# A change to a kernel

A Trainium2 kernel in raw Bass. Each change is traced through the code before it is run; then its result is given, and at the end why.

## The inputs

From the reference program:

~~~python
D_MODEL = 1024
BATCH = 1
SEQ = 512
DEPTH = 1
CTX_LEN = 256
GRID_W = 64
D_MIX = D_MODEL
D_ATTN = D_MIX // 2
D_CONV = D_MIX - D_ATTN
HEAD_DIM = 64
N_Q_HEADS = D_ATTN // HEAD_DIM
N_KV_HEADS = 2
GROUP = N_Q_HEADS // N_KV_HEADS
ROPE_AXIS_DIM = HEAD_DIM // 2
ROPE_THETA = 10000.0
Q_BLOCK = 128
CONV_WIDTH = 31
CONV_PAD = (CONV_WIDTH - 1) // 2
EPS = 1e-6
Q_LO, Q_HI = 0, D_ATTN
K_LO, K_HI = Q_HI, Q_HI + N_KV_HEADS * HEAD_DIM
V_LO, V_HI = K_HI, K_HI + N_KV_HEADS * HEAD_DIM
ZA_LO, ZA_HI = V_HI, V_HI + D_ATTN
GLU_LO, GLU_HI = ZA_HI, ZA_HI + 2 * D_CONV
ZC_LO, ZC_HI = GLU_HI, GLU_HI + D_CONV
D_IN = ZC_HI
DEPTH_2 = 2
BLOCK_Q = 128
LN_EPS = 1e-5
N_SB_HEADS = D_MODEL // (2 * HEAD_DIM)
N_DSA_HEADS = D_MODEL // (2 * HEAD_DIM)
N_IDX_HEADS = 4
IDX_DIM = 64
DSA_TOPK_MAX = 256
N_DIFF_HEADS = D_MODEL // (2 * HEAD_DIM)
DIFF_DIM = HEAD_DIM
D_FF = ((-(-8 * D_MODEL // 3)) + 255) // 256 * 256
SB_W = N_SB_HEADS * HEAD_DIM
DSA_W = N_DSA_HEADS * HEAD_DIM
def setup_inputs(seed=0):
    out = dict(first_inputs(seed))
    for name, value in second_inputs(seed + 1).items():
        if name != "x":
            out[name + "_2"] = value
    return out
def setup_inputs(seed=0):
    import zlib
    import numpy as np
    out = dict(_drawn_inputs(seed))
    spreads = {}
    factors = {'ctx': 3.462,
     'b_mod': 3.222,
     'norm_w': 3.027,
     'q_norm_w': 8.0,
     'k_norm_w': 8.0,
     'conv_b': 7.337,
     'conv_ln_w': 4.039,
     'conv_ln_b': 8.0,
     'b_pw': 6.151,
     'b_mod_2': 3.605,
     'lam_q1_2': 5.914,
     'lam_k1_2': 4.616,
     'lam_q2_2': 4.326,
     'lam_k2_2': 8.0,
     'subln_g_2': 23.225}
    for name, (base, spread) in spreads.items():
        noise = np.random.default_rng([zlib.crc32(name.encode()), seed]).standard_normal(out[name].shape)
        drawn = base * np.exp(spread * noise) if base else spread * noise
        out[name] = jnp.asarray(drawn.astype(out[name].dtype))
    for name, factor in factors.items():
        out[name] = (out[name] * factor).astype(out[name].dtype)
    return out
~~~

## The kernel

This version passes the check below. Parts that the changes do not touch are left out, as marked.

~~~python
from contextlib import ExitStack
import numpy as np
import concourse.bass as bass
from concourse import mybir
ALU = mybir.AluOpType
ACT = mybir.ActivationFunctionType
AX = mybir.AxisListType
F32 = mybir.dt.float32
F32R = mybir.dt.float32r
BF16 = mybir.dt.bfloat16
I32 = mybir.dt.int32
P = 128
SEQ, CTX, D = 512, 256, 1024
TT, CT, KT = SEQ // P, CTX // P, D // P
HD = 64
NH, NKV = 8, 2
# ... lines 17 to 29 stand in the diff
PAD = (TAPS - 1) // 2
EPS = 1e-6
VC, VCC, VC2, VBM, VNW, VCB, VLW, VLB, VBP = 0, 8, 16, 24, 48, 56, 60, 64, 68
NV1 = 72
VBM2 = NV1
NV2 = 96
VLMG, VLMB, VLFG, VLFB = 168, 184, 200, 216
NV3 = 64
VCW = NV1 + NV2 + NV3
NCOL = VCW + 4 * TAPS
N_GLU, N_Q, N_KV, N_ZA, N_ZC, N_PW, N_WO = (0, 5), 2, 4, 7, 9, 11, 13
EVEN, FF = 2500, 2816
SBQ, SBK, SBV, DSQ, DSK, DSV, IXQ, IXK, IXW = 0, 512, 1024, 1536, 2048, 2112, 2176, 2432, 2496
TOPK_AT = {(2, 1): range(4, 5), (2, 2): range(5, 9), (3, 0): range(9, 10), (3, 1): range(10, 14), (3, 2): range(14, 20),
           (4, 0): range(20, 21), (4, 1): range(21, 23)}
TOPK_SB = (23, 26, 30, 33, 37, 40, 44, 48, 48)
SB_BANK = (7, 4, 7, 3, 7, 7, 7, 7)
EVEN_COLS = ((2048, 452), (1536, 512), (0, 512), (512, 512), (1024, 512))
TOPK = 128
LOG_EXP = "natural_log_exp_and_others"
BIG = -1e30
LOWEST = -3.0e38
# ... lines 52 to 63 left out
TURN_AT = {2: 4, 4: 5, 6: 6, 8: 7, 9: 8, 10: 9}
# ... lines 65 to 109 left out
def program(nc, t, out):
    ctx = ExitStack()
    with ctx:
# ... lines 113 to 119 left out
        uH = sb("uH", [P, KT, SEQ], F32R)
        uL = sb("uL", [P, KT, SEQ], F32R)
# ... lines 122 to 145 left out
        ps = ctx.enter_context(nc.psum_tensor("ps", [P, 8, 512], F32))
        acc, X, modp = ps[:, 0:4, :], ps[:, 4:7, :], ps[:, 7, :]
        wT = [[w[:, s, :].rearrange("p (k n) -> p k n", k=KT) for s in range(2)] for w in (wraw, whi, wlo)]
# ... lines 149 to 152 left out
        oTp = [X[:, 0, :], X[:, 1, :], X[:, 2, :], modp[:, :]]
# ... lines 154 to 166 left out
        m_landed = [sem("m_landed0"), sem("m_landed1")]
# ... lines 168 to 171 left out
        tick_done, mrow_rd, msum_rd, modT, mod_rd = sem("tick_done"), sem("mrow_rd"), sem("msum_rd"), sem("modT"), sem("mod_rd")
# ... lines 173 to 190 left out
        aoT, ao_hi, ao_lo = sem("aoT"), sem("ao_hi"), sem("ao_lo")
# ... lines 192 to 279 left out
        def cut(w, c0, n=WCOL):
# ... lines 281 to 327 left out
        def use_of(n):
            if n < N_DN[0]:
                return n
            return N_DN[0] + (n - N_DN[0]) // 3 if n < N_ODD else (n - 8 if n < N_DN[1] else A_DN[1] + (n - N_DN[1]) // 3)
# ... lines 332 to 340 left out
        odd_base = {(use_of(N_ODD) - d) % 2: acc_count(use_of(N_ODD) - d) for d in (1, 2)}
# ... lines 342 to 346 left out
            for tt in tts:
                eng.wait_ge(acc_read[tt % 2], even_base[tt % 2] + 2 * p + tt // 2 + 1)
        def head_scaled(eng, h):
            if h < POOL_HEADS:
                eng.wait_ge(fo_rd, h + 1)
            else:
                eng.wait_ge(fo_last, h + 1 - POOL_HEADS)
        def slot_full(eng, n):
            eng.wait_ge(w_landed[n % 2], landed(n))
        def acc_gone(eng, a):
            counted = a // 2 + 1 - (1 if a > N_PW + 1 else 0)
            eng.wait_ge(acc_read[a % 2], 2 * counted)
        def square(L, x):
            return sqd[:, x] if L % 2 else sqs[:, x]
        def spare(L, i):
            return spd[:, (4, 7, 5, 6)[i]] if L % 2 else sqs[:, KT + i]
        key_bank = X[:, 0:2, :].rearrange("p a n -> p (a n)")[:, 0:768]
        def msum_at(g):
            return sum(8 if q in G_DVE else 11 for q in range(G_POOL, g))
        def msum_after(k):
            g, kp = divmod(k, 4)
            return msum_at(g) + (2 * kp + 2 if g in G_DVE else 3 * kp + 2)
# ... lines 369 to 375 stand in the diff
        biasB = last_raw[:, 0:D]
        gain_diag = last_raw[:, D:2 * D].rearrange("p (k n) -> p k n", k=KT)
        gain_rows = tmp[0:96, :, :].rearrange("p a n -> p (a n)")
        gain_split = uL[0:96, 0:2, :].rearrange("p a n -> p (a n)")
        mean_split = wlo[0:96, NCH % 2, 0:SEQ]
        sum_all, sq_all = spd[:, 2], spd[:, 3]
        last_sq, last_var, last_root = nmx[:, 0:4], nmx[:, 4:8], nmx[:, 8:12]
        def last_bank(i):
            pb = (A_DN[1] + 3) % 2
            return (2 - 2 * pb, 3 - 2 * pb, 6, 7, 2 * pb, 2 * pb + 1, 4, 5)[i]
        block = ctx.enter_context(nc.Block())
        @block.sync
        def _(sp):
            def load_chunk(n):
                if n >= 2:
                    sp.wait_ge(lo_done, n - 1)
                src = sources[n]
                if halved(n):
                    for c, part in src:
                        w = part.shape[2]
                        sp.dma_start(wide[0][n % 2][:, :, w * c:w * c + w], part).then_inc(w_landed[n % 2], 16)
                    return
                dst = wT4[0] if n in N_POINT else (wide[0] if N_PW <= n < NC1 else wT[0])
                sp.dma_start(dst[n % 2][:, 0:src.shape[1], 0:src.shape[2]], src).then_inc(w_landed[n % 2], 16)
            def load_tick(g, kp):
                k = 4 * g + kp
# ... lines 402 to 408 left out
                sp.dma_start(tick_slot(k), src[256 * kp:256 * kp + 256, c0:c0 + GW]
                             .rearrange("(k p) n -> p k n", p=P)).then_inc(m_first[k % 4] if g < 4 else m_landed[k % 2], 16)
# ... lines 411 to 422 left out
            for kp in range(4):
                load_tick(0, kp)
            sp.dma_start(ctok[:, :, :], t["ctx"][0].rearrange("(t p) n -> p t n", p=P)).then_inc(ctx_in, 16)
            load_chunk(0)
            for g in range(1, 4):
                for kp in range(4):
                    load_tick(g, kp)
# ... lines 430 to 438 left out
            for n in range(N_UP[0]):
                load_chunk(n + 2)
                for g_, kps in TICK_LOADS.get(n - NC1, ()) if n >= N_PW else [(group_of(n), ticks_of(n))]:
                    for kp in kps:
                        load_tick(g_, kp)
            def up_loads(l):
                def tick_load(i, kp):
                    sp.wait_ge(msum_rd, 11 * i + msum_after(4 * G_LOOP + kp - 2))
                    sp.dma_start(mraw[:, kp % 2], t["w_mod_2"][1][256 * kp:256 * kp + 256, bass.ds(i * GW, GW)]
                                 .rearrange("(k p) n -> p k n", p=P)).then_inc(m_landed[kp % 2], 16)
                with sp.Fori(0, 10) as i:
                    for e, w in ((0, "w_gate_2"), (1, "w_up_2")):
                        p = (N_UP[l] + e) % 2
                        sp.wait_ge(lo_done, 2 * i + (N_UP[l] + e + 1))
                        sp.dma_start(wT[0][p], t[w][l][:, bass.ds(i * WCOL + WCOL, WCOL)]
                                     .rearrange("(k p) n -> p k n", p=P)).then_inc(w_landed[p], 16)
                        if l == 0:
                            for kp in (2 * e, 2 * e + 1):
                                tick_load(i, kp)
                for e in range(2):
                    load_chunk(N_DN[l] + e)
                    if l == 0:
                        for kp in (2 * e, 2 * e + 1):
                            load_tick(G_LOOP + 10, kp)
            up_loads(0)
            for n in range(N_DN[0], N_UP[1]):
                load_chunk(n + 2)
                if n - N_DN[0] in (1, 2):
                    for kp in (0, 1) if n == N_DN[0] + 1 else (2, 3):
                        load_tick(29, kp)
# ... lines 469 to 474 left out
            for n in range(N_DN[1], NCH - 2):
                load_chunk(n + 2)
                if n == N_DN[1] + 3:
                    sp.wait_ge(mod_rd, 30)
# ... lines 479 to 488 left out
        def _(pool):
# ... lines 490 to 510 left out
            def sum_tick(kp, slot, before, i=None):
                def at(v):
                    return v if i is None else 11 * i + v
                w, v = mraw[:, slot], before + (0, 2, 5, 8)[kp]
                g.tensor_tensor(w, w, cpad[:, 2 * kp:2 * kp + 2, 2:3].to_broadcast([P, 2, GW]), ALU.mult).then_inc(msum_rd, 1)
                pool.wait_ge(msum_rd, at(v + 1))
                if kp == 0:
                    g.tensor_tensor(msum[:], w[:, 0], w[:, 1], ALU.add).then_inc(msum_rd, 1)
                    pool.wait_ge(msum_rd, at(v + 2))
                else:
                    for kk in range(2):
                        g.tensor_tensor(msum[:], msum[:], w[:, kk], ALU.add).then_inc(msum_rd, 1)
                        pool.wait_ge(msum_rd, at(v + 2 + kk))
            pool.wait_ge(consts, 3)
            pool.wait_ge(sin_rd, 2)
            acc_gone(pool, NC1 - 1)
            for i in range(4):
                half, e = (slice(HD, P), 0) if i % 2 == 0 else (slice(0, HD), 1)
                link(g.memset((izH, izL)[i // 2][half, e].bitcast(F32), 0.0))
            link(g.memset(negtri[:], -1.0))
            g.affine_select(out=negtri[:], in_=negtri[:], compare_op=ALU.is_ge, fill=0.0, base=0,
                            pattern=[[-1, P]], channel_multiplier=1)
            g.memset(negone[:], -1.0)
            link(g.memset(smask[:], 0.0))
# ... lines 535 to 545 stand in the diff
                g.tensor_tensor(q[0], q[0], q[1], ALU.add)
                link(g.tensor_tensor(q[2], q[2], q[3], ALU.add))
                link(g.tensor_tensor(q[0], q[0], q[2], ALU.add))
                acc_tile(pool, a - 1, 0)
                acc_tile(pool, a - 1, 1)
                link(g.tensor_tensor(d, xT[:, 4], xT[:, 5], ALU.add))
                pool.wait_ge(ln_sq, 8 * L + 6)
                link(g.tensor_tensor(q[4], q[4], q[5], ALU.add))
                link(g.tensor_tensor(q[0], q[0], q[4], ALU.add))
                acc_tile(pool, a, 0)
                g.tensor_tensor(d, d, xT[:, 6], ALU.add).then_inc(ln_pair, 1)
                pool.wait_ge(ln_sq, 8 * L + 7)
                g.tensor_tensor(q[0], q[0], q[6], ALU.add).then_inc(ln_six, 1)
            far_half(0, use_of(NC1 + 13))
            with pool.Fori(0, 11) as i:
                for kp in range(4):
                    pool.wait_ge(m_landed[kp % 2], 32 * i + 16 * (2 * (G_LOOP - 4) + kp // 2 + 1))
                    if kp == 0:
                        pool.wait_ge(modT, i + G_LOOP)
                    sum_tick(kp, kp % 2, msum_at(G_LOOP), i)
            def turn_pair(r):
                odd_out(pool, PAIR_PIECE[r], range(4))
# ... lines 568 to 596 left out
            far_half(2, use_of(N_ODD + 15))
            far_half(3, A_DN[1] + 3)
        @block.tensor
        def _(pe):
# ... lines 601 to 611 left out
            def tick(g, kp):
                if g >= G_POOL:
                    return
                k = 4 * g + kp
                if g < 4:
                    pe.wait_ge(m_first[k % 4], 16 * (g + 1))
                else:
                    pe.wait_ge(m_landed[k % 2], 16 * ((k - 16) // 2 + 1))
                if kp == 0 and g >= 5 and g != 8:
                    pe.wait_ge(mod_rd, min(g, 8))
                for kk in range(2):
                    for j in range(4):
                        last = mm(sums_bank(g)[32 * j:32 * j + 32, 0:P], cpad[:, 2 * kp + kk, :],
                                  tick_slot(k)[:, kk, j * P:j * P + P],
                                  start=(kp == 0 and kk == 0), stop=(kp == 3 and kk == 1))
                last.then_inc(tick_done, 1)
            def add_partitions(out_):
                for j in range(4):
                    last = mm(out_[:, j:j + 1], msum[:, j * P:j * P + P], ones1, start=True, stop=True)
                last.then_inc(modT, 1)
            def turn_group(g):
                if g < G_POOL:
                    pe.wait_ge(mrow_rd, g + 1)
                    tr(sums_bank(g)[:, P:2 * P], mrow[:], ident[:]).then_inc(modT, 1)
                else:
                    pe.wait_ge(msum_rd, msum_at(g + 1))
                    pe.wait_ge(mod_rd, g)
# ... lines 639 to 658 left out
            def ticks(g, kps=range(4)):
                for kp in kps:
                    tick(g, kp)
# ... lines 662 to 686 left out
            def product(n, a, nk, u0, xh, xl, w_hi, w_lo, turn=None, k0=0, first=True, done=True, ready=u_lo, near=None, ends=None, mid=None):
                pe.wait_ge(lo_done, n + 1)
                if a - 2 in (N_PW, N_PW + 1):
                    pe.wait_ge(u_tmp, U_CV + 2 * (a - 2 - N_PW) + 2)
                elif a >= 2 and first:
                    acc_gone(pe, a - 2)
                steps = [(m, k) for m in range(2) for k in range(nk)]
                if u0 is not None:
                    steps = [(m, k) for k in range(nk) for m in range(2)]
                for i, (m, k) in enumerate(steps):
                    o = acc[:, 2 * (a % 2) + m, :]
                    if i == nk and turn is not None:
                        turn_group(turn)
                    if i == nk and mid is not None:
                        mid()
                    if i == nk and near is not None:
                        near_mean(near)
                    if n == 0 and m == 0:
                        between(k)
                    if u0 is not None and m == 0:
                        pe.wait_ge(ready, u0 + k + 1)
                    h, l = w_hi[n % 2][:, k, m * P:m * P + P], w_lo[n % 2][:, k, m * P:m * P + P]
                    mm(o, h, xh[:, k0 + k], start=(first and k == 0), stop=False)
                    mm(o, h, xl[:, k0 + k], start=False, stop=False)
                    last = mm(o, l, xh[:, k0 + k], start=False, stop=(done and k == nk - 1))
                    if i == nk - 1 and ends is not None:
                        last.then_inc(half_done, 1)
                last.then_inc(chunk_done, 1)
            def by_token(o, n, nt, xh, xl, ncol=WCOL, turn=None, u0=None):
# ... lines 716 to 718 left out
                for i, (tt, k) in enumerate(steps):
                    if i == KT and turn is not None:
                        turn_group(turn)
# ... lines 722 to 731 left out
            whi_v, wlo_v = wT[1], wT[2]
# ... lines 733 to 740 left out
            def query_job(j):
# ... lines 742 to 744 left out
                if j >= 2:
                    pe.wait_ge(mod_rd, 7 + j)
# ... lines 747 to 759 left out
            for n in range(N_PW):
                turn = TURN_AT.get(n)
                if N_Q <= n <= N_KV:
# ... lines 763 to 768 left out
                    by_token(pair[n % 2], n, TT, uH, uL, turn=turn).then_inc(chunk_done, 1)
                else:
                    product(n, n, KT, U_U if n == 0 else None, uH, uL, wT[1], wT[2], turn, mid=middle(n))
                for f in CTX_TILES.get(n, ()):
                    input_tile(f)
                for kp in ticks_of(n)[-2:]:
                    tick(group_of(n), kp)
# ... lines 776 to 795 left out
            def turn(i):
# ... lines 797 to 804 left out
            def values(i):
                h, qt = item(i)
                o = X[:, 2, :] if h % 2 == 0 else modp[:, :]
# ... lines 808 to 819 left out
            for i in range(NS):
                turn(i)
# ... lines 822 to 839 left out
            def out_half(n):
# ... lines 841 to 844 left out
                for i, (m, k) in enumerate(steps):
# ... lines 846 to 851 left out
                    mm(o, h_[:, k, ms], uL[:, x], start=False, stop=False)
# ... lines 853 to 877 left out
            def even_half(n):
# ... lines 879 to 885 left out
                for s_ in range(16):
# ... lines 887 to 894 left out
                    last = mm(o, uL[:, kk, xs], h_[:, k, 0:w_], start=False, stop=(kk == KT - 1))
# ... lines 896 to 918 left out
                mm(o, q_h, izH[:, h % 2, w], start=True, stop=False)
                mm(o, q_h, izL[:, h % 2, w], start=False, stop=False)
                mm(o, q_l, izH[:, h % 2, w], start=False, stop=True).then_inc(ixs_rd, 1)
            project(24)
            acc_gone(pe, NC1 - 1)
            acc_gone(pe, NC1 - 2)
            turn_group(10)
            project(28)
            pe.wait_ge(rp_rd, 1)
            pe.wait_ge(ixq_rd, 1)
            for j in range(3):
                index_job(j)
            project(8)
            pe.wait_ge(ix_lo, 3)
            for i in range(12):
                index_scores(i)
                project(1)
            turn_group(11)
            project(64)
            turn_group(12)
            project(8)
            def sb_job(j):
# ... lines 941 to 946 stand in the diff
                    last = tr(ps[:, SB_BANK[j], tt * P:tt * P + P], T0[:, tt, c0:c0 + P], ident[:])
                last.then_inc(jobT, 1)
            def region(h):
                return ps[:, 4 - 4 * (h % 2):7 - 4 * (h % 2), :].rearrange("p b n -> p (b n)")
            def sb_scores(h):
                z, sl, e = region(h), 4 * ((h // 2) % 2), h % 2
                pe.wait_ge(job_lo, 2 * (h // 2) + 2)
                if h >= 2:
                    pe.wait_ge(zero_rd, 8)
                    pe.wait_ge(wgt_rd, h - 1)
                for kt in range(4):
                    w = SEQ - kt * P
                    o = z[:, ZOFF[kt]:ZOFF[kt] + w]
                    ks, qs = slice(kt * P, kt * P + P), slice(kt * P, SEQ)
                    mm(o, uH[:, sl + 1 + e, ks], uH[:, sl, qs], start=(kt != 3), stop=False, skip_group_check=True)
                    mm(o, uH[:, sl + 1 + e, ks], uL[:, sl, qs], start=False, stop=False, skip_group_check=True)
                    mm(o, uL[:, sl + 1 + e, ks], uH[:, sl, qs], start=False, stop=False, skip_group_check=True)
                    last = mm(o[:, 0:P], identB[:], smask[:], start=False, stop=True, skip_group_check=True)
                last.then_inc(z_rd, 1)
            def sb_suffix(h):
                z, s_ = region(h), spt[:, h % 2]
                pe.wait_ge(sp_rd, h + 1)
                for kt in range(4):
                    for k2 in range(kt, 4):
                        w = SEQ - k2 * P
                        o0 = ZOFF[kt] + (k2 - kt) * P
                        last = mm(z[:, o0:o0 + w], negtri[:] if k2 == kt else negone[:], s_[:, ZOFF[k2]:ZOFF[k2] + w],
                                  start=False, stop=True, skip_group_check=True)
                last.then_inc(arg_rd, 1)
            def sb_values(h):
                pe.wait_ge(wgt_rd, h + 1)
                if h >= 1:
                    pe.wait_ge(so_rd, h)
                for q in range(TT):
                    for kt in range(q + 1):
                        o0 = ZOFF[kt] + (q - kt) * P
                        last = mm(ps[:, 3, q * HD:q * HD + HD], spt[:, h % 2, o0:o0 + P],
                                  T0[:, kt, SBV + h * HD:SBV + h * HD + HD], start=(kt == 0), stop=(kt == q))
                last.then_inc(sv_rd, 1)
            def dsa_job(j):
# ... lines 987 to 995 stand in the diff
                    last = tr(ps[:, 7 if j < 10 else 3, tt * P:tt * P + P], src, ident[:])
                last.then_inc(jobT, 1)
            pe.wait_ge(ixr_rd, 12)
            sb_job(0)
            project(1)
            sb_job(1)
            project(8)
            pe.wait_ge(zero_rd, 4)
            sb_scores(0)
            project(7)
            sb_job(2)
            even_out(pe, 4, range(3))
            sb_scores(1)
            even_out(pe, 4, (3,))
            sb_job(3)
            for h in range(NH):
                sb_suffix(h)
                if h in (1, 3):
                    sb_job(h + 3)
                if h == 5:
                    dsa_job(8)
                if h >= 1:
# ... lines 1018 to 1020 left out
                if h in SB_TURN:
                    pe.wait_ge(job_lo, h + 4)
                    turn_group(SB_TURN[h])
# ... lines 1024 to 1027 left out
            def dsa_scores(i):
# ... lines 1029 to 1035 left out
                q_h, q_l = uH[:, sl, q * P:q * P + P], uL[:, sl, q * P:q * P + P]
                k_h, k_l = uH[:, 1 + h % 2, 0:w], uL[:, 1 + h % 2, 0:w]
# ... lines 1038 to 1064 left out
            for i in range(NS):
# ... lines 1066 to 1072 left out
                if i in DSA_TURN:
                    pe.wait_ge(job_lo, 10 + sum(at < i for at in DSA_JOB))
                    turn_group(DSA_TURN[i])
            dsa_values(NS - 1)
            def mixer_out(l, src):
                for k in range(KT):
                    if k >= 3:
                        pe.wait_ge(ao_lo, 8 * l + k - 2)
# ... lines 1081 to 1111 left out
                    return last
                pe.wait_ge(ln_pair, 4)
                pe.wait_ge(ln_sh, 4)
                mm(X[:, 0, :], onesD[:], spare(3, 0), start=True, stop=False)
                acc_tile(pe, a, 1)
                mm(X[:, 0, :], onesD[:], xT[:, 7], start=False, stop=True).then_inc(ln_mean, 1)
                pe.wait_ge(fin_sum, 1)
                column(sum_all, 4)
                pe.wait_ge(fin_sum, 2)
                column(sq_all, 0).then_inc(ln_var, 1)
                token_tiles(4, 4)
                pe.wait_ge(fin_ml, 1)
                for i in range(4):
                    less_mean(i)
                token_tiles(5, 4)
                less_mean(4)
                token_tiles(6, 4)
                less_mean(5)
                pe.wait_ge(ln_v, 4)
                token_tiles(7, 4)
                less_mean(6)
                less_mean(7)
# ... lines 1134 to 1141 stand in the diff
            mixer_out(0, T0)
            out_product(0, 0, NC1 + 10)
            def feed_forward(l):
                n0, a0 = N_UP[l], use_of(N_UP[l])
                with pe.Fori(0, 11) as i:
                    for e in range(2):
                        p = (n0 + e) % 2
                        pa = (a0 + e) % 2
                        pe.wait_ge(lo_done, 2 * i + (n0 + e + 1))
                        pe.wait_ge(acc_read[pa], 2 * i + acc_count(a0 + e - 2))
                        w_ = [[wT[j][p][:, :, m * P:m * P + P] for m in range(2)] for j in (1, 2)]
                        o = [acc[:, 2 * pa + m, :] for m in range(2)]
                        for k in range(KT if e == 0 else 0):
                            if k == KT // 2 and l == 0:
                                pe.wait_ge(msum_rd, 11 * i + msum_at(G_LOOP))
                                pe.wait_ge(mod_rd, i + G_LOOP - 1)
                                add_partitions(modp)
                            pe.wait_ge(u_hi, U_LN[2 * l] + k + 1)
                            for m in range(2):
                                mm(o[m], w_[0][m][:, k], uH[:, k], start=(k == 0), stop=False)
                                mm(o[m], w_[1][m][:, k], uH[:, k], start=False, stop=False)
                            pe.wait_ge(u_lo, U_LN[2 * l] + k + 1)
                            for m in range(2):
                                last = mm(o[m], w_[0][m][:, k], uL[:, k], start=False, stop=(k == KT - 1))
                        for s_ in range(2 * KT if e else 0):
                            m, k = divmod(s_, KT)
                            mm(o[m], w_[0][m][:, k], uH[:, k], start=(k == 0), stop=False)
                            mm(o[m], w_[0][m][:, k], uL[:, k], start=False, stop=False)
# ... lines 1170 to 1173 left out
                for j in range(4):
                    a = A_DN[l] + j
                    for c in range(3):
# ... lines 1177 to 1184 left out
                        product(n, a, min(8, 22 - 8 * c), None, hH, hL, wT[1], wT[2], 29 if (l, j, c) == (0, 2, 1) else None, 8 * c, c == 0, c == 2,
# ... lines 1186 to 1192 left out
            def odd_half(n):
# ... lines 1194 to 1196 left out
                if n == N_ODD:
                    acc_gone(pe, use_of(N_ODD) - 1)
                    acc_gone(pe, use_of(N_ODD) - 2)
                for k in range(4 if p == 0 else 0):
# ... lines 1201 to 1207 left out
                    for tt in range(TT):
                        xs = slice(tt * P, tt * P + P)
                        last = mm(acc[:, tt, :], uL[:, kk, xs], h_[:, k], start=False, stop=(kk == KT - 1))
# ... lines 1211 to 1215 left out
                for s_ in range(16 if p else 0):
# ... lines 1217 to 1222 left out
                    last = mm(o, uL[:, kk, xs], h_[:, k], start=False, stop=(kk == KT - 1))
# ... lines 1224 to 1291 left out
            pe.wait_ge(mod_rd, 30)
# ... lines 1293 to 1315 left out
            acc_gone(pe, use_of(N_ODD + 11))
            acc_gone(pe, use_of(N_ODD + 10))
# ... lines 1318 to 1321 left out
        def _(act):
# ... lines 1323 to 1340 left out
            def copy_group(g):
# ... lines 1342 to 1344 left out
                if g >= 1:
                    act.wait_ge(modT, g)
# ... lines 1347 to 1381 left out
            for n in range(N_PW):
# ... lines 1383 to 1416 left out
                for f in CTX_TILES.get(n, ()):
# ... lines 1418 to 1615 left out
            def out_steps(L, n0):
                for j in range(4):
                    if j == 3:
                        nc.scalar.preload_act_table_set(LOG_EXP)
                        squares(L, use_of(n0 + 3), (4, 5, 6, 7))
# ... lines 1621 to 1624 left out
                    if j == 1:
                        squares(L, use_of(n0 + 3), range(4))
# ... lines 1627 to 1656 left out
            def feed_forward(l):
                n0, a0 = N_UP[l], use_of(N_UP[l])
# ... lines 1659 to 1792 left out
        def _(dve):
# ... lines 1794 to 1803 left out
            def group_columns(g):
                dve.wait_ge(modT, g + 1)
                if g < 6:
                    c = 4 * FIRST_GROUPS[g]
                    o, b = mod1[:, c:c + 4, :], cols[:, VBM + c:VBM + c + 4]
                    src = sums_bank(g)[:, P:2 * P].rearrange("p (j r) -> p j r", r=32)[:, :, 0:2]
                    V.tensor_tensor(o, src, b.unsqueeze(2).to_broadcast([P, 4, 2]), ALU.add).then_inc(mod_rd, 1)
                else:
                    b = 4 * (g - 6)
                    src = sums_bank(g)[:, P:2 * P].rearrange("p (j r) -> p j r", r=32)[:, :, 2] if g < G_POOL else added(g)
                    V.tensor_tensor(mod2[:, b:b + 4], src, cols[:, VBM2 + b:VBM2 + b + 4], ALU.add).then_inc(mod_rd, 1)
# ... lines 1815 to 1827 left out
            def scales(half):
                for g in (2 * half, 2 * half + 1):
                    group_columns(g)
                dve.wait_ge(mod_rd, 2 * half + 2)
# ... lines 1832 to 1844 left out
            for i in range(8):
                if i == 4:
                    low(3, uL[:, 3], uH[:, 3])
                    scales(1)
                modulate(i)
                if i >= 1 and i != 4:
                    low(i - 1, uL[:, i - 1], uH[:, i - 1])
            low(7, uL[:, 7], uH[:, 7])
# ... lines 1853 to 1906 left out
            for n in range(N_PW):
# ... lines 1908 to 1910 left out
                if n == 10:
                    group_columns(9)
                    query_low(0)
                    query_low(1)
                if n in (2, 4):
                    group_columns(3 + n // 2)
# ... lines 1917 to 1941 left out
                for f in CTX_TILES.get(n, ()):
# ... lines 1943 to 1950 left out
                if n in TAPS_AT:
# ... lines 1952 to 1955 left out
                    for q in range(tapped, tapped + TAPS_AT[n]):
                        tap(q)
                        if n in COLUMNS_AT and q == tapped + (0 if n == 5 else TAPS_AT[n] // 2):
                            group_columns(COLUMNS_AT[n])
# ... lines 1960 to 1966 left out
            def head_out(h):
                dve.wait_ge(pv_rd, 8 * (h // 2) + 7 + h % 2)
                o = X[:, 2, :] if h % 2 == 0 else modp[:, :]
# ... lines 1970 to 2005 left out
            for j in range(2):
                low(U_AT + j, uL[:, j], uH[:, j])
# ... lines 2008 to 2010 left out
            low(U_AT + 2, uL[:, 2], uH[:, 2])
            centred(1)
            low(U_AT + 3, uL[:, 3], uH[:, 3])
# ... lines 2014 to 2017 left out
            def rope_angles():
# ... lines 2019 to 2025 left out
                for i, (turn, shift) in enumerate(((0.25, float(np.pi / 2)), (0.0, 0.0))):
                    link(V.tensor_scalar(kk, ang, float(1 / (2 * np.pi)), turn, ALU.mult, ALU.add))
# ... lines 2028 to 2037 left out
            def sum_step(g_, kt):
                if kt == 0:
                    dve.wait_ge(modT, g_)
                k = 4 * g_ + kt // 2
                dve.wait_ge(m_landed[k % 2], 16 * ((k - 16) // 2 + 1))
                w, c = mraw[:, k % 2, kt % 2, :], cpad[:, kt, 2:3]
                if kt == 0:
                    V.tensor_scalar(msum[:], w, c, None, ALU.mult).then_inc(msum_rd, 1)
                else:
                    dve.wait_ge(msum_rd, msum_at(g_) + kt)
                    V.scalar_tensor_tensor(msum[:], w, c, msum[:], ALU.mult, ALU.add).then_inc(msum_rd, 1)
            def sum_group(g_):
                for kt in range(KT):
                    sum_step(g_, kt)
# ... lines 2052 to 2066 left out
            def turned_low(x):
                low(U_B2 + x, uL[:, x], uH[:, x])
            dve.wait_ge(chunk_done, N_PW + 1)
            for kt in range(4):
                sum_step(10, kt)
# ... lines 2072 to 2076 left out
            low(U_CV, uL[:, 4], uH[:, 4])
            dve.wait_ge(out_tile, 1)
            convolved(2)
            low(U_CV + 1, uL[:, 5], uH[:, 5])
            dve.wait_ge(chunk_done, N_PW + 3)
            convolved(3)
            low(U_CV + 2, uL[:, 6], uH[:, 6])
            low(U_CV + 3, uL[:, 7], uH[:, 7])
            split_low(N_PW + 4)
            rope_angles()
            dve.wait_ge(mod_rd, 10)
# ... lines 2088 to 2094 left out
            for kt in range(4, KT):
                sum_step(10, kt)
# ... lines 2097 to 2208 left out
            def topks(p, at):
                for r_ in TOPK_AT.get((p, at), ()):
                    topk(r_)
            for p in range(4):
# ... lines 2213 to 2223 left out
                if p == 0:
                    group_columns(10)
                    for kt in range(4):
                        sum_step(11, kt)
# ... lines 2228 to 2234 left out
                if p == 2:
                    group_columns(11)
                    for kt in range(4):
                        sum_step(12, kt)
# ... lines 2239 to 2244 left out
                if p == 0:
                    for kt in range(4, KT):
                        sum_step(11, kt)
# ... lines 2248 to 2256 left out
                if p == 2:
                    turn_rest()
                    for kt in range(4, KT):
                        sum_step(12, kt)
                if p == 3:
                    group_columns(12)
# ... lines 2263 to 2265 left out
            def job_low(j, sl, bank, keys):
                dve.wait_ge(job_hi, j + 1)
                if keys:
                    V.tensor_tensor(uL[0:HD, sl + 1], ps[0:HD, bank, :], uH[0:HD, sl + 1].bitcast(F32), ALU.subtract)
                    V.tensor_tensor(uL[HD:P, sl + 2], ps[HD:P, bank, :], uH[HD:P, sl + 2].bitcast(F32),
                                    ALU.subtract).then_inc(job_lo, 1)
                else:
                    V.scalar_tensor_tensor(uL[:, sl], ps[:, bank, :], 0.125, uH[:, sl].bitcast(F32),
# ... lines 2274 to 2282 left out
                V.scalar_tensor_tensor(spt[:, h % 2], region(h), 0.0, zw[:, h % 2], ALU.max, ALU.add).then_inc(sp_rd, 1)
            def sb_out(h):
                dve.wait_ge(sv_rd, h + 1)
                V.tensor_copy(T0[:, :, h * HD:h * HD + HD], ps[:, 3, 0:256].rearrange("p (t d) -> p t d", t=4))\
                    .then_inc(so_rd, 1)
            sb_low(0)
            sb_low(1)
            even_tile_out(4, 1)
            topks(4, 1)
            sb_max(0)
            even_tile_out(4, 3)
            sb_low(2)
            sb_low(3)
            split_low(NC1 + 11)
            for h in range(NH):
                steps = range(TOPK_SB[h], TOPK_SB[h + 1])
                if h + 1 < NH:
                    sb_max(h + 1)
                if h in (1, 3):
                    sb_low(h + 3)
                if h == 5:
                    job_low(8, 0, 7, True)
# ... lines 2305 to 2312 stand in the diff
                        topk(steps[kt])
                if h in (1, 3):
                    sb_low(h + 4)
                if h == 5:
                    job_low(9, 0, 7, False)
                if h < 7:
                    topk(steps[-1])
            def dsa_low(p):
                job_low(9 + p, 4 * (p % 2), 3, False)
            def dsa_max(i):
                w = (i % 4 + 1) * P
                dve.wait_ge(ds_rd, i + 1)
                V.tensor_reduce(nmx[:, i:i + 1], ps[:, 4 + i % 3, 0:w], AX.X, ALU.max, negate=True).then_inc(dmx_rd, 1)
            def dsa_move(i):
                w = (i % 4 + 1) * P
                dve.wait_ge(dt_rd, i + 1)
                if i >= 2:
                    dve.wait_ge(dpv_rd, i - 1)
                V.tensor_copy(ptdT[:, i % 2, 0:w], ps[:, i % 2, 0:w]).then_inc(dpt_rd[i % 2], 1)
            def dsa_out(h):
                dve.wait_ge(dpv_rd, 4 * h + 4)
                link(V.reciprocal(rinv[:, 4 * h:4 * h + 4], rsum[:, 4 * h:4 * h + 4]))
                V.tensor_tensor(T0[:, :, 512 + h * HD:512 + h * HD + HD],
                                ps[:, 2 + 5 * (h % 2), 0:256].rearrange("p (t d) -> p t d", t=4),
                                rinv[:, 4 * h:4 * h + 4].unsqueeze(2).to_broadcast([P, 4, HD]), ALU.mult).then_inc(do_rd, 1)
            dsa_max(0)
            dsa_max(1)
            sb_out(NH - 1)
            for i in range(NS):
                if i % 2 == 0:
                    dsa_move(i)
                if i in DSA_JOB:
                    dsa_low(DSA_JOB[i])
                if i + 2 < NS:
                    dsa_max(i + 2)
                if i >= 4 and i % 4 == 1:
# ... lines 2349 to 2361 stand in the diff
                    dve.wait_ge(ao_hi, 8 * l + k + 1)
                    if l:
                        dve.wait_ge(subg_rd, 1)
                        V.scalar_tensor_tensor(uL[:, k], X[:, k % 3, :], subg[:, 0:1], uH[:, k].bitcast(F32),
                                               ALU.mult, ALU.subtract).then_inc(ao_lo, 1)
                    else:
                        V.tensor_tensor(uL[:, k], X[:, k % 3, :], uH[:, k].bitcast(F32), ALU.subtract).then_inc(ao_lo, 1)
            def fold(L):
                l = L // 2
                gain = cols[:, (VLMG, VLFG)[L % 2] + 8 * l:(VLMG, VLFG)[L % 2] + 8 * l + 8]
                bias = cols[:, (VLMB, VLFB)[L % 2] + 8 * l:(VLMB, VLFB)[L % 2] + 8 * l + 8]
                f = [fcol[:, L, i] for i in range(4)]
                if L < 3:
                    sc_, sh = (mod(l, 4), mod(l, 3)) if L % 2 == 0 else (mod(1, 1), mod(1, 0))
                    link(V.scalar_tensor_tensor(f[0], sc_, 1.0, gain, ALU.add, ALU.mult))
                    link(V.scalar_tensor_tensor(f[1], sc_, 1.0, bias, ALU.add, ALU.mult))
                    link(V.tensor_tensor(f[1], f[1], sh, ALU.add))
                a = ALPHA if L < 3 else 1.0
                link(V.tensor_scalar(f[2], gain, a, None, ALU.mult))
                link(V.tensor_scalar(f[3], bias, a, None, ALU.mult))
            def add_out(L, n, j, a):
                if j < 3:
# ... lines 2384 to 2396 left out
                link(V.tensor_tensor(spare(L, 2), xT[:, 2], xT[:, 3], ALU.add))
                V.tensor_tensor(spare(L, 3), spare(L, 3), spare(L, 2), ALU.add).then_inc(ln_pre, 1)
            def shift(L):
                dve.wait_ge(ln_m4, L + 1)
                for x in (4, 5, 0, 1, 2, 3, 6, 7):
                    last = V.scalar_tensor_tensor(xT[:, x], X[:, 0, :], -2.0, xT[:, x], ALU.mult, ALU.add)
                    if x < 4:
                        last.then_inc(ln_d, 1)
                last.then_inc(ln_sh, 1)
                dve.wait_ge(ln_sh, L + 1)
            def out_steps(L, l, n0):
                dve.wait_ge(ax_rd, 8 * (L + 1))
                link(V.tensor_scalar(g1p[:, L], mod(l, 2), 1.0, None, ALU.add))
                for j in range(4):
                    n = n0 + j
                    if j == 2:
                        shift(L)
                    if j == 3:
                        dve.wait_ge(mod_rd, 16 if L == 0 else 30)
                        fold(L)
                    add_out(L, n, j, use_of(n))
                    if j == 1:
# ... lines 2419 to 2426 stand in the diff
                def centred(x):
                    V.tensor_tensor(xT[:, x], xT[:, x], X[:, 0, :], ALU.subtract).then_inc(ln_t, 1)
                def low_part(x):
                    i = U_LN[L] + x
                    dve.wait_ge(u_hi, i + 1)
                    V.scalar_tensor_tensor(uL[:, x], tmp[:, i % 2], fcol[:, L, 1, x:x + 1], uH[:, x].bitcast(F32),
                                           ALU.add, ALU.subtract).then_inc(u_lo, 1)
                dve.wait_ge(ln_row, L + 1)
                dve.wait_ge(ln_var, L + 1)
                V.tensor_tensor(var, X[:, 1, :], sq, ALU.subtract).then_inc(ln_v, 1)
                for x in range(3):
                    centred(x)
                dve.wait_ge(ln_rs, 2 * L + 2)
                for x in range(8):
                    i = U_LN[L] + x
                    dve.wait_ge(u_lo, i - 1)
                    dve.wait_ge(ln_t, 16 * L + x + 1)
                    V.scalar_tensor_tensor(tmp[:, i % 2], xT[:, x], fcol[:, L, 0, x:x + 1], R,
                                           ALU.mult, ALU.mult).then_inc(u_tmp, 1)
                    if x:
                        low_part(x - 1)
                        if x + 2 < 8:
# ... lines 2449 to 2475 left out
            def feed_forward(l):
                n0, a0 = N_UP[l], use_of(N_UP[l])
                L = 2 * l + 1
                if l == 0:
                    dve.wait_ge(mod_rd, 17)
                    V.tensor_scalar(g1p[:, 1, 0:4], mod(0, 5)[:, 0:4], 1.0, None, ALU.add).then_inc(h_lo, 1)
                with dve.Fori(0, 11) as i:
                    if l == 0:
                        dve.wait_ge(modT, i + G_LOOP)
                        V.tensor_tensor(mod2[:, bass.ds(4 * i + 4 * (G_LOOP - 7), 4)], modp[:, 0:4],
                                        cols[:, bass.ds(4 * i + (VBM2 + 4 * (G_LOOP - 7)), 4)], ALU.add).then_inc(mod_rd, 1)
# ... lines 2487 to 2500 left out
                if l == 0:
                    group_columns(G_LOOP + 10)
                    dve.wait_ge(h_lo, 1)
                    dve.wait_ge(mod_rd, G_LOOP)
# ... lines 2505 to 2508 left out
                for j in range(4):
                    for c in range(3):
# ... lines 2511 to 2513 left out
                        if j == 3 and c == 1:
                            dve.wait_ge(mod_rd, 30)
                            if l == 0:
                                fold(L)
                        if l == 0 and (j, c) in ((1, 0), (1, 1)):
                            for kt in range(4 * c, 4 * c + 4):
                                sum_step(29, kt)
                        if l == 0 and (j, c) == (2, 2):
                            group_columns(29)
# ... lines 2523 to 2709 left out
~~~

## The check

Each version is built for the chip and then run in the instruction-level simulator with its race detector on. The run must end, and the outputs must be finite and agree with the reference within bounds. A version can fail by a data race, a semaphore race, a deadlock, NaN or inf, wrong values, a read of memory that it has not written, or a refusal by the build. The simulator fills memory that was never written with NaN and refuses most reads of bytes that still belong to an earlier tile.

## Change 1, to the kernel above

~~~diff
--- before.py
+++ after.py
@@ -17,13 +17,12 @@
 WCOL = 256
 GW = 512
 TAPS = 31
-SB_TURN = {4: 13}
-DSA_TURN = {11: 14, 23: 15}
+SB_TURN = {0: 13, 2: 14, 4: 15}
+DSA_TURN = {6: 16}
 DSA_JOB = {2: 1, 8: 2, 14: 3}
-OUT_TURN = {0: 16}
 TICK_LOADS = {-6: [(10, (0, 1))], -4: [(10, (2, 3))], 0: [(11, (0, 1))], 1: [(11, (2, 3))], 3: [(12, (0, 1))], 4: [(12, (2, 3))],
               9: [(13, (0, 1, 2, 3))], 10: [(g, (0, 1, 2, 3)) for g in (14, 15, 16)], 11: [(17, (0, 1, 2, 3))]}
-G_DVE = (*range(10, 18), 29)
+G_DVE = (10, 11, 12, 17, 29)
 G_LOOP = 18
 CTX_TILES = {0: range(16, 19), 1: range(19, 22), 2: range(22, 24)}
 G_POOL = 10
@@ -369,7 +368,7 @@
         def tick_slot(k):
             return mfirst[:, k % 4] if k < 16 else mraw[:, k % 2]
         def added(g):
-            return ps[:, 3, 256:260] if 14 <= g <= 15 else modp[:, 0:4]
+            return ps[:, 3, 256:260] if g == 16 else modp[:, 0:4]
         def sums_bank(g):
             return acc[:, g, :] if g < 4 else (X[:, 2, :] if g == 8 else modp)
         last_raw = mraw[:, :, :, :].rearrange("p a b n -> p (a b n)")
@@ -535,11 +534,19 @@
             g.affine_select(out=smask[:], in_=smask[:], compare_op=ALU.is_gt, fill=BIG, base=0,
                             pattern=[[1, P]], channel_multiplier=-1).then_inc(rp_rd, 1)
             pool.wait_ge(rp_rd, 1)
+            def early_group(g_):
+                pool.wait_ge(modT, g_)
+                for kp in range(4):
+                    pool.wait_ge(m_landed[kp % 2], 16 * (2 * (g_ - 4) + kp // 2 + 1))
+                    sum_tick(kp, kp % 2, msum_at(g_))
+            early_group(13)
             for i in range(8):
                 w, sl, e = (uH, uL)[i // 2 % 2], i // 4, i % 2
                 half = slice(HD, P) if e == 0 else slice(0, HD)
                 pool.wait_ge(chunk_done, NC1 + 9 + sl)
                 g.memset(w[half, 4 * sl + 1 + e].bitcast(F32), 0.0).then_inc(zero_rd, 1)
+            for g_ in (14, 15, 16):
+                early_group(g_)
             def far_half(L, a):
                 q, d = [square(L, x) for x in range(7)], spare(L, 0)
                 pool.wait_ge(ln_sq, 8 * L + 4)
@@ -941,6 +948,8 @@
                 c0 = (SBQ, SBK)[j % 2] + (j // 2) * P
                 if j == 0:
                     pe.wait_ge(mod_rd, 13)
+                if j in (4, 6):
+                    pe.wait_ge(mod_rd, 12 + j // 2)
                 if j >= 2:
                     pe.wait_ge(job_lo, j)
                 for tt in range(TT):
@@ -987,9 +996,7 @@
                 pe.wait_ge(job_lo, j)
                 if j >= 8:
                     pe.wait_ge(dq_rd, TT)
-                    pe.wait_ge(mod_rd, 14)
-                if j >= 10:
-                    pe.wait_ge(mod_rd, 14 if j < 12 else 15)
+                    pe.wait_ge(mod_rd, 16 if j < 11 else 17)
                 for tt in range(TT):
                     src = kdd[:, tt].rearrange("p e d -> p (e d)") if j == 8 else \
                         T0[:, tt, DSQ + (j - 9) * P:DSQ + (j - 9) * P + P]
@@ -1134,8 +1141,7 @@
             def out_product(L, l, n0):
                 for j in range(4):
                     n = n0 + j
-                    turn = OUT_TURN.get(j) if l == 0 else None
-                    product(n, use_of(n), KT, 8 * l if not j else None, uH, uL, wT[1], wT[2], turn, ready=ao_lo,
+                    product(n, use_of(n), KT, 8 * l if not j else None, uH, uL, wT[1], wT[2], ready=ao_lo,
                             near=L if j == 2 else None, ends=L if j == 3 else None)
                 moments(L, use_of(n0 + 3))
             pe.wait_ge(do_rd, NH)
@@ -2305,8 +2311,6 @@
                 if h >= 1:
                     sb_out(h - 1)
                 for kt in range(4):
-                    if h < 4 and kt % 2 == 0:
-                        sum_step(13, 2 * h + kt // 2)
                     if kt == 1 and h in SB_TURN:
                         group_columns(SB_TURN[h])
                     if kt < len(steps) - 1:
@@ -2349,13 +2353,6 @@
                     dsa_out(i // 4 - 1)
                 if i - 1 in DSA_TURN:
                     group_columns(DSA_TURN[i - 1])
-                if i < 8:
-                    sum_step(14, i)
-                if 13 <= i < 21:
-                    sum_step(15, i - 13)
-                if i >= 25:
-                    sum_step(16, i - 25)
-            sum_step(16, 7)
             dsa_out(NH - 1)
             def mixer_low(l, ks=range(KT)):
                 for k in ks:
@@ -2419,8 +2416,7 @@
                         near_sum(L, use_of(n0 + 3))
                     if j < 3:
                         split_low(n + 2)
-                    if l == 0 and j in OUT_TURN:
-                        group_columns(OUT_TURN[j])
+                    if l == 0 and j == 0:
                         sum_group(17)
             def norm(L, n):
                 sq, var, R = spare(L, 3), spare(L, 2), X[:, 2, :]
~~~

### Trace

1. Hunks in order.
- `SB_TURN` becomes {0:13, 2:14, 4:15}, `DSA_TURN` {6:16}, `OUT_TURN` goes, and `G_DVE` loses 13 to 16. This moves `msum_at`, `msum_after` and counts on `msum_rd` from group 13 on.
- `added(g)`: group 16 alone uses bank 3 columns 256:260; 14 and 15 move to bank 7.
- Pool: `early_group(13)` before the eight zero memsets, and 14, 15, 16 after them. It touches `mraw`, `msum`, `cpad`, `modT`, `m_landed` and `msum_rd`.
- PE `sb_job`: new waits on `mod_rd` for j = 4 and 6.
- PE `dsa_job`: waits become 16 for j < 11, else 17.
- `out_product`: no turn.
- DVE: the `sum_step` calls for 13 to 16 go; `sum_group(17)` stays at j == 0.

2. Do the counts agree? `msum_at(13)` = 24, `msum_at(14)` = 35, then 46, 57, `msum_at(17)` = 68, `msum_at(18)` = 76. `sum_tick` increments 2 times for kp 0 and 3 for each other kp: 11 in all, offsets (0,2,5,8). For group 13 the waits are 25, 26; then 27, 28, 29; then 30 to 32; last 33 to 35. `msum_after` uses `3 * kp + 2`, giving 26, 29, 32, 35, each the last increment of its tick. The counts agree.

3. Landing waits. `early_group` waits for `16 * (2 * (g_ - 4) + kp // 2 + 1)`. For g = 13, kp = 0 this is 304; the DVE form with k = 52 gives 16 * (36 // 2 + 1) = 304. For g = 16, kp = 3, k = 67: 16 * (2*12 + 1 + 1) = 416, and (51 // 2 + 1) * 16 = 416. They are equal. The body of `load_tick` is left out in part; `msum_after` is the printed helper for its slot reuse, and `up_loads` uses it that way.

4. Who else touches `msum`? Pool first waits `modT >= g_`, which is the completion of the previous group's `add_partitions`, the reader of `msum`. PE itself waited `msum_at(13)` = 24 before group 12, so DVE's writes are ordered too. The later DVE writer, `sum_group(17)`, waits `modT >= 17` at kt 0, so group 16 has been read. Within Pool each dependent add is preceded by a wait on `msum_rd`. Operands are SBUF only, so no PSUM reaches Pool.

5. Does `early_group(13)` ahead of the zero memsets close a cycle? PE needs `zero_rd >= 4` before `sb_scores(0)`. Pool needs `modT >= 13`, from `turn_group(12)`, issued earlier than `sb_job(0)`. It needs the ticks of group 13, which SP issues after `load_chunk(NC1 + 11)`, whose wait is `lo_done >= NC1 + 10`. Projects issued before `turn_group(12)` total 24+28+8+12+64 = 136 units of 16 per chunk; after `project(8)` there are 144, so `chunk_done` is NC1+9. The following `project(1)` already consumes chunk NC1+9, which needs its split finished. So SP is released before PE reaches the wait on zeros. Ticks 2 and 3 depend only on Pool's consumption of ticks 0 and 1. No cycle.

6. Zeros for the second slot set wait `chunk_done >= NC1 + 10`, at unit 160, after `project(7)`. `sb_scores(h)` for h >= 2 waits `zero_rd >= 8`, while heads 0 and 1 use slot 0, covered by 4. The later memsets hit the opposite half-partitions from those `job_low` writes. Groups 14 to 16 come after the zeros, so the zeros do not wait on them.

7. Group 13 on PE at h = 0. `job_lo >= 4` covers job 2, the previous tenant of bank 7, and job 3 in bank 3. `turn_group(13)` waits `msum_rd >= 35` and `mod_rd >= 13`. DVE does `sb_low(0..3)` before its head loop; then `sb_max(1)` needs `sb_scores(1)`, issued before PE's loop. `group_columns(13)` at kt 1 takes `mod_rd` to 14. `sb_job(4)` in bank 7 waits `12 + 4 // 2` = 14. Closed.

8. Group 14, h = 2: `job_lo >= 6` covers jobs 4 and 5. Pool starts at `modT >= 14`, given at h = 0. SP's loads of 14 need `lo_done >= NC1 + 11`; DVE's `split_low(NC1 + 11)` stands before the loop, so that is met. `sb_job(6)` waits `mod_rd >= 15`, the columns of 14. Group 15, h = 4: `job_lo >= 8` covers 6 and 7; `dsa_job(8)` at h = 5 waits 16, after DVE's columns at h = 4. Job 5 follows 4 and job 7 follows 6 on PE, so neither overtakes the group read. Bank 7 never has a PE write beside a DVE read.

9. Can DVE block before those columns? At h it needs `sb_max(h+1)` and `sb_out(h-1)`. The values call is in omitted lines 1018 to 1020, which precede the turn; the next scores call is in omitted lines. The existing turn at h = 4 had the same position, and the DVE call is at the same kt; only heads 0 and 2 are new, and h = 0 has no `sb_out`.

10. Group 16 at i = 6, bank 3. `job_lo >= 10 + 1` = 11 covers job 10, bank 3's last tenant. DVE's `sb_out(NH - 1)` precedes job 10's low part, so the value columns are read. Columns are taken at DVE i = 7, giving `mod_rd` 17. Job 11 waits 17, DVE consuming it at i = 8, after i = 7.

11. Is the gap of two items enough? DVE at i = 7 first does `dsa_max(9)`, needing `ds_rd >= 10`. PE's job placement is omitted. Job 12 goes to query slot 4, which heads 2 and 3 (items up to 15) still read, and DVE takes it at i = 14 before `dsa_max(16)`; that suggests scores run two items ahead, so at item 8 scores through 9 are issued. The order in lines 1066 to 1072 cannot be confirmed, and this stays the least certain spot.

12. Loads of chunk NC1+13 now sit behind group 16's ticks 0 and 1, consumed by Pool after `modT >= 16` from h = 4. Nothing there depends on that chunk. Group 17's ticks need only 16's ticks 2 and 3.

13. Later consumers. The `mod_rd >= 16` at j = 3 is met by 17. Feed-forward i = 0 waits `msum_rd >= 76` = 68 + 8 and `mod_rd >= 17`. Pool's loop base is `msum_at(18)`, and its first wait is `modT >= 18`. `up_loads` at i = 1, kp 0 waits 11 + 68 + 6 = 85; group 18's tick 2 ends at 76 + 8 = 84, and 85 is tick 3's product, whose load is already issued. Reachable.

14. Removed DVE steps held only waits on `modT`, `m_landed` and `msum_rd`, all for `msum` and `mraw`. Nothing printed leans on them for other buffers.

15. Weighing: no fault was found. The riskiest new access is group 13's write into bank 7 at h = 0, closed by `job_lo >= 4` before it and `pe.wait_ge(mod_rd, 12 + j // 2)` after it. The remaining doubt is a hang around job 11 in omitted lines. The forecast is a pass.

Verdict before the run: it passes the check (chance of passing: 86 in 100).

### Result

The version passed the check. It also gave the right result on a Trainium2 chip.

## Why change 1 passed

A near version deadlocked:

~~~text
DeadlockException: Deadlock detected!
simulate(): machine quiescent with 47 timeline(s) still parked — deadlock:
  core 0 I-10963: parked on SemWait { wait: SyncWait { sync_type: semaphore, id: 176, ant_name: Some("job_hi"), wait_mode: sem_ge_imm, wait_value: Some(12), wait_reg: None }, receive_overhead_ns: 7 }
  core 0 I-276: parked on SemWait { wait: SyncWait { sync_type: semaphore, id: 124, ant_name: Some("msum_rd"), wait_mode: sem_ge_imm, wait_value: Some(70), wait_reg: None }, receive_overhead_ns: 0 }
[cut]
~~~

From that version to this one:

~~~diff
--- before.py
+++ after.py
@@ -19,5 +19,5 @@
 TAPS = 31
 SB_TURN = {0: 13, 2: 14, 4: 15}
-DSA_TURN = {7: 16}
+DSA_TURN = {6: 16}
 DSA_JOB = {2: 1, 8: 2, 14: 3}
 TICK_LOADS = {-6: [(10, (0, 1))], -4: [(10, (2, 3))], 0: [(11, (0, 1))], 1: [(11, (2, 3))], 3: [(12, (0, 1))], 4: [(12, (2, 3))],
~~~

The tightest place is DVE item 8. There `if i in DSA_JOB: dsa_low(DSA_JOB[i])` runs `job_low(11, ...)`, which waits `job_hi` for 12. That needs PE's `dsa_job(11)`, now gated by `pe.wait_ge(mod_rd, 16 if j < 11 else 17)`. The count 17 comes only from `group_columns(16)`, called on DVE by `if i - 1 in DSA_TURN`, which stands after `dsa_low` in the same trip. With `DSA_TURN = {6: 16}` the call falls in trip 7, one trip before `job_low(11)`, so job 11 can proceed.

With `{7: 16}` the call moves to trip 8, behind `job_low(11)`. DVE then needs job 11, and job 11 needs the columns that DVE has not reached. The message fits: a timeline is parked on `job_hi` for 12. The second, on `msum_rd` for 70, is likely the load of group 17's tick 2: 68 + 2, given by the first product pair of `sum_group(17)`, which DVE never reaches. The message does not show PE's wait on `mod_rd`, but the code gives it.

The deciding rule comes from the code: an engine's waits block its later instructions, so the columns must precede the job that depends on them. The chip run of the passing version was correct; the near version on a chip is not run.

The trace in hindsight. Step 10 decided it: columns at DVE trip 7, job 11 consumed at trip 8.

Step 12 is false: "Group 17's ticks need only 16's ticks 2 and 3". That holds for ticks 0 and 1; tick 2 waits `msum_rd` for 70 = 68 + 2, from group 17 itself. Step 13 is false: "its first wait is `modT >= 18`"; the `m_landed` wait, 464 on the first trip, stands before it. Neither changes the result.

Steps 3, 9 and 11 lean on left-out lines, and step 11 on an inferred scores lead. The pass settles step 11's doubt about a hang around job 11 in the simulated run.

To carry over. When a transposed group is moved between loop items and a later job waits on its columns, list both engines' order within each trip and check that the columns are taken before the trip whose earlier call waits for that job.
